# A change to a kernel

A Trainium2 kernel in raw Bass. Each change is traced through the code before it is run; then its result is given, and at the end why.

## The inputs

From the reference program:

~~~python
D_MODEL = 1024
BATCH = 1
SEQ = 256
DEPTH = 2
GRID_W = 64
CTX_LEN = 256
CHUNK = 128
Q_BLOCK = 128
RET_HEADS = 4
RET_DK = 32
RET_DV = 64
GLA_HEADS = 4
GLA_DK = 32
GLA_DV = 64
GLA_LOWRANK = 16
GLA_TAU = 16.0
DIFF_HEADS = 4
DIFF_DH = 64
ROPE_BASE = 10000.0
D_MIX = RET_HEADS * RET_DV + GLA_HEADS * GLA_DV + 2 * DIFF_HEADS * DIFF_DH
IN_WIDTHS = (RET_HEADS * RET_DK, RET_HEADS * RET_DK, RET_HEADS * RET_DV, RET_HEADS * RET_DV,
             GLA_HEADS * GLA_DK, GLA_HEADS * GLA_DK, GLA_HEADS * GLA_DV, GLA_HEADS * GLA_DV, GLA_LOWRANK,
             2 * DIFF_HEADS * DIFF_DH, 2 * DIFF_HEADS * DIFF_DH, 2 * DIFF_HEADS * DIFF_DH)
N_IN = 3088
N_EXPERTS = 64
TOP_K = 6
N_GROUPS = 8
TOPK_GROUPS = 4
D_EXPERT = 256
D_SHARED = 256
ROUTED_SCALE = 2.5
MOE_BLOCK = 128
EPS = 1e-6
kernel_name = 'hybrid_ret_gla_diffattn_moe_dit_block'
_drawn_inputs = setup_inputs
def setup_inputs(seed: int = 0) -> dict:
    key = jax.random.key(seed)
    ks = jax.random.split(key, 32)
    f32 = jnp.float32
    L, D = DEPTH, D_MODEL
    nrm = lambda k, shape, s: jax.random.normal(k, shape, f32) * s
    gamma = 1.0 - 2.0 ** (-5.0 - jnp.arange(RET_HEADS, dtype=f32))
    ret_logit0 = jnp.log(gamma) - jnp.log1p(-gamma)
    return {
        'x': nrm(ks[0], (BATCH, SEQ, D), 1.0),
        'c': nrm(ks[1], (BATCH, D), 1.0),
        'ctx': nrm(ks[2], (BATCH, CTX_LEN, D), 1.0),
        'c_ctx': nrm(ks[3], (D,), 1.0),
        'w_mod': nrm(ks[4], (L, D, 6 * D), 0.5 * D ** -0.5),
        'b_mod': nrm(ks[5], (L, 6 * D), 0.01),
        'g_pre_mix': 1.0 + nrm(ks[6], (L, D), 0.05),
        'g_post_mix': 1.0 + nrm(ks[7], (L, D), 0.05),
        'g_pre_ffn': 1.0 + nrm(ks[8], (L, D), 0.05),
        'g_post_ffn': 1.0 + nrm(ks[9], (L, D), 0.05),
        'w_in': nrm(ks[10], (L, D, N_IN), D ** -0.5),
        'w_out': nrm(ks[11], (L, D_MIX, D), D_MIX ** -0.5),
        'ret_decay_logit': ret_logit0[None, None, :] + nrm(ks[12], (L, 2, RET_HEADS), 0.1),
        'gla_w_gate': nrm(ks[13], (L, 2, GLA_LOWRANK, GLA_HEADS * GLA_DK), GLA_LOWRANK ** -0.5),
        'gla_b_gate': nrm(ks[14], (L, 2, GLA_HEADS * GLA_DK), 0.1),
        'gla_norm_g': 1.0 + nrm(ks[15], (L, GLA_DV), 0.05),
        'diff_lambda': nrm(ks[16], (L, 4, DIFF_DH), 0.1),
        'diff_norm_g': 1.0 + nrm(ks[17], (L, 2 * DIFF_DH), 0.05),
        'w_router': nrm(ks[18], (L, D, N_EXPERTS), D ** -0.5),
        'router_bias': nrm(ks[19], (L, N_EXPERTS), 0.01),
        'w_exp_gate': nrm(ks[20], (L, N_EXPERTS, D, D_EXPERT), D ** -0.5),
        'w_exp_up': nrm(ks[21], (L, N_EXPERTS, D, D_EXPERT), D ** -0.5),
        'w_exp_down': nrm(ks[22], (L, N_EXPERTS, D_EXPERT, D), D_EXPERT ** -0.5),
        'w_sh_gate': nrm(ks[23], (L, D, D_SHARED), D ** -0.5),
        'w_sh_up': nrm(ks[24], (L, D, D_SHARED), D ** -0.5),
        'w_sh_down': nrm(ks[25], (L, D_SHARED, D), D_SHARED ** -0.5),
    }
def setup_inputs(seed=0):
    import zlib
    import numpy as np
    out = dict(_drawn_inputs(seed))
    spreads = {}
    factors = {}
    for name, (base, spread) in spreads.items():
        noise = np.random.default_rng([zlib.crc32(name.encode()), seed]).standard_normal(out[name].shape)
        drawn = base * np.exp(spread * noise) if base else spread * noise
        out[name] = __import__('jax').numpy.asarray(drawn.astype(out[name].dtype))
    for name, factor in factors.items():
        out[name] = (out[name] * factor).astype(out[name].dtype)
    return out
~~~

## The kernel

This version passes the check below. Parts that the changes do not touch are left out, as marked.

~~~python
import math
from contextlib import ExitStack
import numpy as np
import concourse.bass as bass
from concourse import mybir
D = 1024
P = 128
KO = D // P
DEPTH = 2
SEQ = 256
CTX = 256
TOK = SEQ + CTX
TILES = TOK // P
GRID_W = 64
N_IN = 3088
NE = 64
TOPK = 6
# ... lines 18 to 21 left out
SLOTS = 64
SLOTW = 3 * KO * DE
NSLOT = 4
# ... lines 25 to 27 left out
GLA_SCALE = 32 ** -0.5
DIFF_SCALE = 64 ** -0.5
TAU = 16.0
# ... lines 31 to 36 stand in the diff
    n = tokens * TOPK // SLOTS
    return (n + NSLOT - 1) // NSLOT * NSLOT
def shape_constants():
# ... lines 40 to 43 left out
    def rope(dh):
        quarter, half = dh // 4, dh // 2
        dd = i % dh
        which, w = dd // half, dd % half
# ... lines 48 to 52 left out
        first = w < quarter
# ... lines 54 to 80 left out
    c["zero"] = np.zeros((P, 96), f)
    q = np.arange(SEQ)[None, None, :]
    k = (np.arange(2)[None, :, None] * P + i[:, None, None])
# ... lines 84 to 90 stand in the diff
for _k, _v in CONSTS.items():
    COFF[_k] = (_at, _v.shape[1])
    _at += _v.shape[1]
CWIDTH = _at
def hybrid_block(nc, x, c, ctx, c_ctx, w_mod, b_mod, g_pre_mix, g_post_mix, g_pre_ffn, g_post_ffn,
# ... lines 96 to 98 left out
    f32, u32, i32 = mybir.dt.float32, mybir.dt.uint32, mybir.dt.int32
    ALU, ACT, AX = mybir.AluOpType, mybir.ActivationFunctionType, mybir.AxisListType
    stack = ExitStack()
    sems = {}
    def sem(name):
        if name not in sems:
            sems[name] = stack.enter_context(nc.semaphore(name))
# ... lines 106 to 111 stand in the diff
        wreg = sb("wreg", 2 * SLOTW)
        qkreg = sb("qkreg", SLOTW)
        vreg = sb("vreg", SLOTW)
        areg = sb("areg", SLOTW)
        tmp = sb("tmp", 4096)
# ... lines 117 to 125 left out
        lamt = sb("lamt", DEPTH * 8)
# ... lines 127 to 129 left out
        mskt = sb("mskt", len(LEVELS) * P, mybir.dt.uint8)
        retc = sb("retc", DEPTH * 5 * 4)
        st = sb("st", 512)
# ... lines 133 to 142 stand in the diff
        ngt = sb("ngt", 1, i32, parts=1)
        eps = sb("eps", 1)
        bank = [stack.enter_context(nc.psum_tensor(f"bank{i}", [P, 512], f32)) for i in range(8)]
        def const(name, parts=P):
# ... lines 147 to 154 stand in the diff
        mixT = areg[:, 0:TILES * D].rearrange("p (k t) -> p k t", k=KO)
        slot = [wreg[:, 0:SLOTW], wreg[:, SLOTW:2 * SLOTW], qkreg[:, :], vreg[:, :]]
        qk = qkreg[:, :].rearrange("p (n t) -> p n t", t=TOK)
# ... lines 158 to 177 left out
        full = [sem(f"bank{i}_full") for i in range(8)]
        free = [sem(f"bank{i}_free") for i in range(8)]
        uses, where, turn = [0] * 8, {}, {"g": 0, "l": 0}
        pools = {"g": (0, 1, 2, 3, 4, 5), "l": (6, 7)}
        def bank_of(pe, key, pool="g"):
# ... lines 183 to 189 left out
        def done(ins, key):
            ins.then_inc(full[where[key][0]], 1)
        def product(eng, key):
            b, n = where[key]
            eng.wait_ge(full[b], n + 1)
            return bank[b]
        def release(ins, key):
            ins.then_inc(free[where[key][0]], 1)
        def taken(eng, key):
            b, n = where[key]
            eng.wait_ge(free[b], n + 1)
        def ge(eng, s, v):
            if not (isinstance(v, int) and v <= 0):
                eng.wait_ge(s, v)
        class Chain:
            def __init__(self, eng, name):
                self.eng, self.s, self.n = eng, sem(name), 0
            def __call__(self, ins):
                self.n += 1
                ins.then_inc(self.s, 1)
                self.eng.wait_ge(self.s, self.n)
            def mark(self, ins):
                self.n += 1
                ins.then_inc(self.s, 1)
            def wait(self):
                if self.n:
                    self.eng.wait_ge(self.s, self.n)
        BOOT_LOADS = 28
        def boot(eng):
            eng.wait_ge(sem("boot_loaded"), 16 * BOOT_LOADS)
        def last_use(l, i):
# ... lines 221 to 233 stand in the diff
            else:
                eng.wait_ge(sem(f"x_done{l - 1}"), t + 1)
        @block.tensor
        def _(pe):
            mm, tr = nc.tensor.matmul, nc.tensor.transpose
            boot(pe)
            pe.wait_ge(sem("cond_done"), 1)
            for l in range(DEPTH):
# ... lines 242 to 244 left out
                def loaded(i, n=1):
                    loads[i % 2] += 16 * n
                    pe.wait_ge(sem(f"w{l}_{i % 2}_loaded"), loads[i % 2])
# ... lines 248 to 250 left out
                for k in range(KO):
                    w = loaded(k).rearrange("p (j n k) -> p j n k", j=6, k=KO)
                    for j in range(6):
                        for o in range(KO):
                            at = (j * KO + o) * 2
# ... lines 256 to 457 left out
                def broadcast(j, s, key):
                    for half in range(2):
                        b = bank_of(pe, key + (half,))
                        for i in range(4):
                            last = mm(b[:, i * P:(i + 1) * P], mcol[:, j, half * 4 + i, s:s + 1].to_broadcast([P, P]),
                                      ident, start=True, stop=True)
# ... lines 464 to 509 left out
                done(last, ("rank", l))
                b = bank_of(pe, ("cnt", l))
                for t in range(nt):
# ... lines 513 to 519 stand in the diff
                done(mm(b[:, 0:NE], xcol.to_broadcast([NE, P]), const("exc_b", NE)[:, 0:NE], start=True, stop=True), ("xs", l))
                b = bank_of(pe, ("xe", l))
# ... lines 522 to 528 left out
                pe.wait_ge(sem(f"shared_h{l}"), 2)
                for t in range(nt):
                    for half in range(2):
                        b = bank_of(pe, ("sd", l, t, half))
                        for m in range(2):
                            last = mm(b[:, :], areg[:, 4096 + m * 512 + t * P:4096 + m * 512 + (t + 1) * P],
# ... lines 535 to 601 stand in the diff
        def _(sp):
            n = [0]
            def load(dst, src):
                n[0] += 1
                sp.dma_start(dst, src).then_inc(sem("boot_loaded"), 16)
# ... lines 607 to 626 left out
            for l in range(DEPTH):
# ... lines 628 to 642 left out
                for k in range(KO):
                    slot_free(k)
                    sp.dma_start(slot[k % 2], w_mod[l].rearrange("(p k) n -> p k n", k=KO)[:, k, :])\
                        .then_inc(sem(f"w{l}_{k % 2}_loaded"), 16)
                for i, (col, width) in enumerate(IN_LOADS):
                    slot_free(KO + i)
                    s = (KO + i) % 2
                    sp.dma_start(slot[s][:, 0:KO * width].rearrange("p (k n) -> p k n", k=KO),
                                 w_in[l].rearrange("(p k) n -> p k n", k=KO)[:, :, col:col + width])\
                        .then_inc(sem(f"w{l}_{s}_loaded"), 16)
                for half in range(2):
                    slot_free(13 + half)
                    s = (13 + half) % 2
                    sp.dma_start(slot[s][:, 0:4096].rearrange("p (k n) -> p k n", k=KO),
                                 w_out[l].rearrange("(p k) n -> p k n", k=KO)[:, :, half * 512:(half + 1) * 512])\
                        .then_inc(sem(f"w{l}_{s}_loaded"), 16)
                slot_free(15)
                for dst, src in ((slot[1][:, 0:2048], w_sh_gate[l].rearrange("(p k) n -> p (k n)", k=KO)),
                                 (slot[1][:, 2048:4096], w_sh_up[l].rearrange("(p k) n -> p (k n)", k=KO)),
                                 (slot[1][:, 4096:6144], w_sh_down[l].rearrange("(p m) n -> p (m n)", m=2))):
                    sp.dma_start(dst, src).then_inc(sem(f"w{l}_1_loaded"), 16)
                def expert(e, j):
# ... lines 665 to 671 stand in the diff
                sp.wait_ge(sem(f"h2_{l}"), nt)
                expert(2, 2)
# ... lines 674 to 677 left out
                with sp.Fori(1, HAND) as g:
                    for j in range(NSLOT):
                        sp.wait_ge(sem(f"down{l}"), (g - 1) * NSLOT + j + 1)
                        expert(g * NSLOT + j, j)
                sp.wait_ge(sem(f"routed{l}"), 1)
                ng = sp.value_load(ngt[0:1, 0:1], min_val=0, max_val=extra_blocks(nt * P) // NSLOT) + NE // NSLOT
                with sp.Fori(HAND, ng) as g:
                    for j in range(NSLOT):
                        e = sp.value_load(tab[0:1, bass.ds(g * NSLOT + j, 1)], min_val=0, max_val=NE - 1)
# ... lines 687 to 695 stand in the diff
            sp.wait_ge(sem("stored"), 32)
        @block.scalar
        def _(act):
            A = nc.scalar.activation
# ... lines 700 to 706 left out
            A(lamt[:, 4:8], lamt[:, 0:4], ACT.Exp).then_inc(sem("boot_exps"), 1)
            act.wait_ge(sem("boot_ready"), 1)
            for l in range(DEPTH):
                nt = nt_of(l)
                ntok = nt * P
                nx = extra_blocks(ntok)
                def copy(out_, in_, key, scale=1.0, func=ACT.Copy):
                    release(A(out_, in_, func, scale=scale), key)
                def root_mean_square(src, junk, s, name):
                    chain(A(junk, src, ACT.Square, accum_out=st[:, s:s + 1]))
                    A(st[:, s + 1:s + 2], st[:, s:s + 1], ACT.Sqrt, scale=1.0 / D, bias=eps[:, 0:1])\
                        .then_inc(sem(name), 1)
# ... lines 719 to 726 left out
                for t in range(TILES):
                    s = 0 if t < 2 else 1
                    for half in range(2):
                        key = ("t1", l, t, half)
                        b = product(act, key)
                        for i in range(4):
                            k = half * 4 + i
                            last = A(hT[:, k, t * P:(t + 1) * P], b[:, i * P:(i + 1) * P], ACT.Identity,
                                     scale=mcol[:, SC1, k, s:s + 1], bias=mcol[:, SH1, k, s:s + 1])
# ... lines 736 to 856 left out
                copy(rsc[:, 0:nt * NE], product(act, ("rt", l))[:, 0:nt * NE], ("rt", l), func=ACT.Sigmoid)
                for m in range(2):
# ... lines 859 to 902 stand in the diff
            TT, TS, STT = V.tensor_tensor, V.tensor_scalar, V.scalar_tensor_tensor
            link = Chain(dve, "dve_chain")
# ... lines 905 to 911 stand in the diff
            TS(small[:, 16:32], retl[:, :], 0.0, None, ALU.min)
            lp = tmp[:, 0:512].rearrange("p (n two a) -> p n two a", two=2, a=64)
            prod4 = tmp[:, 512:768].rearrange("p (n a) -> p n a", a=64)
            link(TT(prod4, lp[:, :, 0, :], lp[:, :, 1, :], ALU.mult))
            total(lamt[:, 0:4], prod4).then_inc(sem("boot_sums"), 1)
# ... lines 917 to 921 left out
            for l in range(DEPTH):
                TT(lamt[:, 8 + l:9 + l], e4[:, l, 1:2], e4[:, l, 0:1], ALU.subtract)
                TS(diffg[:, l * 128:(l + 1) * 128], diffg[:, l * 128:(l + 1) * 128], 1.0 - lam_init(l), None, ALU.mult)
                link(TT(r5[:, l, 0:2, :], zmin[:, l], lnz[:, l], ALU.subtract))
                TS(lamt[:, 8 + l:9 + l], lamt[:, 8 + l:9 + l], -lam_init(l), None, ALU.add)
# ... lines 927 to 939 stand in the diff
                    if t >= 2:
                        product(dve, ("t1", l, t - 2, 1))
# ... lines 942 to 956 left out
                for i, n in enumerate((RQ, RK, 4, 5, 6, 7, 8, 9, 10, 11)):
# ... lines 958 to 964 left out
                    TT(qk[:, n, 0:SEQ], qk[:, n, 0:SEQ], part, ALU.add).then_inc(sem(f"roped{l}"), 1)
                for t in range(TILES):
                    key = ("z", l, t)
                    dve.wait_ge(sem(f"lnz{l}"), t + 1)
                    b = product(dve, key)
                    a = 1024 + (t % 2) * 512
                    release(STT(la[:, t, :], b[:, 0:256], 0.0, tmp[:, a:a + 256], ALU.min, ALU.subtract), key)
                for h in range(4):
                    key = ("gs", l, "d", h)
                    b = product(dve, key)
                    release(STT(attd[:, h, 0:nt, :], b[:, 0:ntok].rearrange("p (t a) -> p t a", t=nt), 2.0,
                                ident.unsqueeze(1).to_broadcast([P, nt, P]), ALU.mult, ALU.mult), key)
# ... lines 977 to 1022 left out
                for h in range(4):
# ... lines 1024 to 1033 left out
                    for kt in range(TILES):
                        key = ("rs", l, h, kt)
                        b = product(dve, key)
                        if kt < 2:
                            ins = TT(ratt(h, kt), b[:, 0:SEQ], D4[:, kt, 1, :], ALU.mult)
                        else:
                            at = 1024 + (kt - 2) * 512
# ... lines 1041 to 1107 left out
                row = const("row")
# ... lines 1109 to 1146 left out
                n6 = nt * TOPK
# ... lines 1148 to 1155 left out
                w6, rk, xs, q6, lo = (small[:, 512 + 24 * i:512 + 24 * i + n6] for i in range(5))
# ... lines 1157 to 1161 left out
                for m in range(2):
                    taken(dve, ("sh", l, m, 0))
                    key = ("sh", l, m, 1)
                    b = product(dve, key)
                    ins = TT(areg[:, 4096 + m * 512:4096 + m * 512 + ntok], areg[:, 5120 + m * 512:5120 + m * 512 + ntok],
                             b[:, 0:ntok], ALU.mult)
                    release(ins, key)
                    taken(dve, key)
                    V.tensor_copy(lamt[:, 14:15], lamt[:, 8:9]).then_inc(sem(f"shared_h{l}"), 1)
                b = product(dve, ("rank", l))
                release(TT(PR4, OH, per(b[:, 0:nt * NE], NE).unsqueeze(2).to_broadcast(full4), ALU.mult), ("rank", l))
                taken(dve, ("rank", l))
                link(total(rk, PR3))
                b = product(dve, ("cnt", l))
                release(V.tensor_copy(small[0:NE, 1:2], b[0:NE, 0:1]), ("cnt", l))
# ... lines 1177 to 1187 left out
                TS(small[0:NE, 128:128 + nx], row[0:NE, 0:nx], small[0:NE, 2:3], None, ALU.is_ge).then_inc(sem(f"ended{l}"), 1)
                b = product(dve, ("nx", l))
                release(V.tensor_copy(small[0:1, 3:4], b[0:1, 0:1]), ("nx", l))
# ... lines 1191 to 1202 left out
                    link(STT(q6, rk, float(SLOTS * j), q6, ALU.is_ge, ALU.add))
                STT(lo, q6, -float(SLOTS), rk, ALU.mult, ALU.add)
                link(TT(xs, xs, q6, ALU.add))
# ... lines 1206 to 1261 stand in the diff
                for t in range(nt):
                    s = 0 if t < 2 else 1
                    dve.wait_ge(sem(f"rms4_{l}"), t + 1)
                    link(V.reciprocal(st[:, 40 + t:41 + t], st[:, 25 + 2 * t:26 + 2 * t]))
                    f = areg[:, t * D:(t + 1) * D]
                    link(STT(f, f, st[:, 40 + t:41 + t], qkreg[:, s * D:(s + 1) * D], ALU.mult, ALU.mult))
                    TT(Xt[:, t, :], Xt[:, t, :], f, ALU.add).then_inc(sem(f"x_done{l}"), 1)
# ... lines 1269 to 1280 stand in the diff
                for t in range(nt):
                    pool.wait_ge(sem(f"h2_{l}"), t + 1)
                    pool.dma_start(h2d[l][t * P:(t + 1) * P, :], tmp[:, (t % 2) * D:(t % 2 + 1) * D])\
                        .then_inc(sem(f"h2_stored{l}"), 16)
                    pool.wait_ge(sem(f"h2_stored{l}"), 16 * (t + 1))
                pool.wait_ge(sem(f"routed{l}"), 1)
# ... lines 1287 to 1323 stand in the diff
def kernel(**inputs):
    import concourse.bacc as bacc
    from concourse.bass_utils import run_bass_kernel_spmd
# ... lines 1327 to 1336 left out
~~~

## The check

Each version is built for the chip and then run in the instruction-level simulator with its race detector on. The run must end, and the outputs must be finite and agree with the reference within bounds. A version can fail by a data race, a semaphore race, a deadlock, NaN or inf, wrong values, a read of memory that it has not written, or a refusal by the build. The simulator fills memory that was never written with NaN and refuses most reads of bytes that still belong to an earlier tile. The race detector takes semaphore waits and drains, with what follows from them, as order. Queue order serves between TensorE's matmuls and transposes, except in the row-tile case below; on another engine it does not order a compute instruction's write after an earlier compute instruction's read, whatever the distance. It also counts as data races, when nothing orders them, two engines on one PSUM bank and 32-partition quadrant, reads included; two matmuls from different row tiles of one tiling mode into one bank and quadrant; and two Pool instructions in which different Q7 cores both read or both write the same 16 partitions, the cores being counted from each operand's start partition. A wait on an engine's compute instruction covers its earlier compute instructions. Most reads of SBUF or PSUM bytes last written under another tensor's name are refused, padding included.

## Change 1, to the kernel above

~~~diff
--- before.py
+++ after.py
@@ -31,6 +31,7 @@
 ROUTED_SCALE = 2.5
 IN_LOADS = ((0, 768), (768, 768), (1536, 528), (2064, 512), (2576, 512))
 BIG = 1e30
+ROUND = 2.0 ** 23
 def lam_init(layer):
     return 0.8 - 0.6 * math.exp(-0.3 * layer)
 def extra_blocks(tokens):
@@ -84,7 +85,6 @@
     c["dist"] = (q - k).reshape(P, 2 * SEQ).astype(f)
     c["row"] = np.broadcast_to(np.arange(P, dtype=f), (P, P))
     c["tok1"] = (np.arange(TILES)[None, :] * P + i[:, None] + 1).astype(f)
-    c["pad"] = np.stack([i + SEQ * (2 - l) + 1 for l in range(DEPTH)], 1).astype(f)
     return c, np.concatenate(masks, 1).astype(f)
 CONSTS, MASKS = shape_constants()
 COFF, _at = {}, 0
@@ -106,6 +106,8 @@
         return sems[name]
     def sb(name, width, dt=f32, parts=P):
         return stack.enter_context(nc.sbuf_tensor(name, [parts, width], dt))
+    def nt_of(l):
+        return TILES if l < DEPTH - 1 else 2
     with stack:
         X = sb("X", TILES * D)
         hreg = sb("hreg", TILES * D)
@@ -133,10 +135,9 @@
         glrT = areg[0:LOWRANK + 1, 6144 - TOK:6144]
         rsc = hreg[:, 3072:4096]
         small = tmp[:, 3448:4096]
-        idx = sb("idx", NE + extra_blocks(TOK) + NSLOT, u32)
-        wsl = sb("wsl", NE + extra_blocks(TOK) + NSLOT)
-        idxb = sb("idxb", NSLOT, u32)
-        wb = sb("wb", NSLOT)
+        idx = sb("idx", (NE + extra_blocks(TOK) + NSLOT) // 2, u32)
+        idxb = sb("idxb", 2, u32)
+        back = sb("back", TILES * TOPK, u32)
         ei8 = sb("ei8", TILES * 8, u32)
         gi8 = sb("gi8", TILES * 8, u32)
         tab = sb("tab", NE + extra_blocks(TOK), i32, parts=1)
@@ -147,8 +148,15 @@
             at, w = COFF[name]
             return cst[0:parts, at:at + w]
         ident = const("ident")
-        h2d = [nc.dram_tensor(f"h2_rows{l}", (SEQ * (2 - l) + SLOTS, D), f32).ap() for l in range(DEPTH)]
-        accd = [nc.dram_tensor(f"acc_rows{l}", (SEQ * (2 - l) + SLOTS, D), f32).ap() for l in range(DEPTH)]
+        h2d = [nc.dram_tensor(f"h2_rows{l}", (nt_of(l) * P, D), f32).ap() for l in range(DEPTH)]
+        yd = [nc.dram_tensor(f"expert_rows{l}", ((NE + extra_blocks(nt_of(l) * P)) * SLOTS, D), f32).ap()
+              for l in range(DEPTH)]
+        xgb = [hreg[:, i * D:(i + 1) * D] for i in range(2)]
+        xTb = [hreg[:, (2 + i) * D:(3 + i) * D] for i in range(2)]
+        yb = [tmp[:, i * 512:(i + 1) * 512] for i in range(NSLOT)]
+        silub, hidb, hidTb = ([tmp[:, at + i * P:at + (i + 1) * P] for i in range(2)] for at in (2048, 2304, 2560))
+        NBACK = 8
+        backb = [(vreg[:, i * D:(i + 1) * D] if i < 6 else qkreg[:, (i - 4) * D:(i - 3) * D]) for i in range(NBACK)]
         Xt = X[:, :].rearrange("p (t d) -> p t d", t=TILES)
         hT = hreg[:, :].rearrange("p (k t) -> p k t", k=KO)
         mix = hreg[:, :].rearrange("p (t d) -> p t d", t=TILES)
@@ -221,13 +229,8 @@
             return {8: ("v", l, 0, 3), 9: ("v", l, 1, 3), 10: ("qk", l, DQ + 3), 11: ("qk", l, DK + 3),
                     12: ("v", l, 2, 3), 13: ("m", l, 0, nt_of(l) - 1)}[i]
         block = stack.enter_context(nc.Block())
-        def nt_of(l):
-            return TILES if l < DEPTH - 1 else 2
         def streams(l):
             return (0, 1) if l < DEPTH - 1 else (0,)
-        def shared_stored(eng, l):
-            for par in range(2):
-                eng.wait_ge(sem(f"sh_stored{l}_{par}"), 16 * nt_of(l) // 2)
         def x_ready(eng, l, t):
             if l == 0:
                 boot(eng)
@@ -513,7 +516,7 @@
                     last = mm(b[0:NE, 0:1], msk[:, t * NE:(t + 1) * NE], const("ones")[:, 0:1], start=(t == 0), stop=(t == nt - 1))
                 done(last, ("cnt", l))
                 nx = extra_blocks(ntok)
-                nbt = NE + nx + NSLOT
+                npr = (NE + nx + NSLOT) // 2
                 xcol = small[0:NE, 0:1]
                 pe.wait_ge(sem(f"xcol{l}"), 1)
                 b = bank_of(pe, ("xs", l))
@@ -535,67 +538,73 @@
                                       wd[:, m, half * 512:(half + 1) * 512], start=(m == 0), stop=(m == 1))
                         done(last, ("sd", l, t, half))
                 b = bank_of(pe, ("slot", l), "l")
-                Lh = hreg[:, 1536:3072].rearrange("p (n s) -> p n s", s=SLOTS)
-                for t in range(nt):
-                    pe.wait_ge(sem(f"onehots{l}"), t + 1)
-                    Hh = tmp[:, 2048:2048 + TOPK * 2 * nbt].rearrange("p (k a) -> p k a", k=TOPK)
-                    for k in range(TOPK):
-                        last = mm(b[0:SLOTS, 0:2 * nbt], Lh[:, t * TOPK + k, :], Hh[:, k, :],
-                                  start=(t == 0 and k == 0), stop=(t == nt - 1 and k == TOPK - 1))
-                    if t < nt - 1:
-                        last.then_inc(sem(f"slots_used{l}"), 1)
-                    else:
-                        done(last, ("slot", l))
+                Lh = hreg[:, 0:nt * TOPK * P].rearrange("p (n s) -> p n s", s=P)
+                Hh = tmp[:, 2048:2048 + nt * TOPK * npr].rearrange("p (n a) -> p n a", a=npr)
+                pe.wait_ge(sem(f"onehots{l}"), 1)
+                for i in range(nt * TOPK):
+                    last = mm(b[:, 0:npr], Lh[:, i, :], Hh[:, i, :], start=(i == 0), stop=(i == nt * TOPK - 1))
+                done(last, ("slot", l))
                 for i in range(8):
                     pe.wait_ge(free[i], uses[i])
                 pe.wait_ge(sem(f"routed{l}"), 1)
                 ng = pe.value_load(ngt[0:1, 0:1], min_val=0, max_val=nx // NSLOT) + NE // NSLOT
-                def tokens_T(b, par):
-                    ge(pe, sem(f"gathered{l}_{par}"), (b + 2 - par) * 8)
-                    ge(pe, sem(f"xT_copied{l}"), b - 1)
-                    xg = hreg[0:SLOTS, par * D:(par + 1) * D].rearrange("p (n k) -> p n k", k=KO)
-                    mm(bank[par][:, 0:SLOTS], xg[:, :, 0], ident[0:SLOTS, 0:SLOTS], start=True, stop=True)
+                def tokens_T(q, par):
+                    ge(pe, sem(f"gathered{l}_{par}"), (q + 2 - par) * 8)
+                    ge(pe, sem(f"xT0_copied{l}"), q)
+                    ge(pe, sem(f"xT1_copied{l}"), q)
+                    xg = xgb[par].rearrange("p (n k) -> p n k", k=KO)
+                    mm(bank[0][:, 0:P], xg[:, :, 0], ident, start=True, stop=True)
                     for k in range(1, KO):
-                        last = tr(bank[par][:, k * SLOTS:(k + 1) * SLOTS], xg[:, :, k], ident[0:SLOTS, 0:SLOTS])
+                        last = tr(bank[k // 4][:, k % 4 * P:(k % 4 + 1) * P], xg[:, :, k], ident)
                     last.then_inc(sem(f"xT{l}"), 1)
-                def gate_up(b, g, j):
-                    pe.wait_ge(sem(f"we{l}_{j}_loaded"), (g + 1) * 48)
-                    ge(pe, sem(f"xT_copied{l}"), b + 1)
-                    ge(pe, sem(f"hidden{l}"), b - 1)
-                    w = slot[j][:, 0:4096].rearrange("p (w k n m) -> p w k n m", w=2, k=KO, m=2)
-                    xT = hreg[:, 2048 + (j % 2) * 512:2560 + (j % 2) * 512].rearrange("p (k s) -> p k s", k=KO)
-                    for a in range(2):
+                def gate_up(b, j, ks):
+                    w = slot[j][:, 0:4096].rearrange("p (a k n) -> p a k n", a=2, k=KO)
+                    xT = xTb[j // 2].rearrange("p (k s) -> p k s", k=KO)[:, :, j % 2 * SLOTS:(j % 2 + 1) * SLOTS]
+                    for k in ks:
                         for m in range(2):
-                            for k in range(KO):
-                                last = mm(bank[2 + j % 2][:, (a * 2 + m) * SLOTS:(a * 2 + m + 1) * SLOTS],
-                                          w[:, a, k, :, m], xT[:, k, :], start=(k == 0), stop=(k == KO - 1))
-                    last.then_inc(sem(f"gate_up{l}"), 1)
+                            last = mm(bank[2 + j % 2][m * SLOTS:(m + 1) * SLOTS, 0:2 * P].rearrange("p (a n) -> p a n", a=2),
+                                      xT[:, k, :], w[:, :, k, m * P:(m + 1) * P], start=(k == 0), stop=(k == KO - 1))
+                    return last
+                def hidden_T(b, j):
+                    ge(pe, sem(f"hidden{l}"), b + 1)
+                    ge(pe, sem(f"hidT_copied{l}"), b - 1)
+                    mm(bank[4 + j % 2][:, 0:P], hidb[j % 2], ident, start=True, stop=True).then_inc(sem(f"hidT{l}"), 1)
                 def down(b, j):
-                    ge(pe, sem(f"hidden{l}"), b + 1)
-                    ge(pe, sem(f"y0_out{l}"), b - 1)
-                    ge(pe, sem(f"y1_out{l}"), b - 1)
+                    ge(pe, sem(f"hidT_copied{l}"), b + 1)
+                    ge(pe, sem(f"y_out{l}"), b - 1)
                     w = slot[j][:, 4096:6144].rearrange("p (m n) -> p m n", m=2)
-                    hid = hreg[:, 3072 + (j % 2) * 128:3200 + (j % 2) * 128]
-                    for half in range(2):
-                        for m in range(2):
-                            last = mm(bank[4 + 2 * (j % 2) + half][0:SLOTS, :], hid[:, m * SLOTS:(m + 1) * SLOTS],
+                    for m in range(2):
+                        for half in range(2):
+                            last = mm(bank[6 + j % 2][half * SLOTS:(half + 1) * SLOTS, :], hidTb[j % 2][:, m * SLOTS:(m + 1) * SLOTS],
                                       w[:, m, half * 512:(half + 1) * 512], start=(m == 0), stop=(m == 1))
                     last.then_inc(sem(f"down{l}"), 1)
                 def group(g):
                     for j in range(NSLOT):
                         b = g * NSLOT + j
-                        tokens_T(b + 1, (j + 1) % 2)
-                        gate_up(b, g, j)
-                        if not (isinstance(b, int) and b == 0):
+                        first = isinstance(b, int) and b == 0
+                        if j % 2:
+                            tokens_T(g * 2 + (j + 1) // 2, (j + 1) // 2 % 2)
+                        pe.wait_ge(sem(f"we{l}_{j}_loaded"), (g + 1) * 48)
+                        if j % 2 == 0:
+                            ge(pe, sem(f"xT0_copied{l}"), g * 2 + j // 2 + 1)
+                            ge(pe, sem(f"xT1_copied{l}"), g * 2 + j // 2 + 1)
+                        ge(pe, sem(f"hidden{l}"), b - 1)
+                        gate_up(b, j, range(KO // 2))
+                        if not first:
+                            hidden_T(b - 1, (j - 1) % NSLOT)
+                        gate_up(b, j, range(KO // 2, KO)).then_inc(sem(f"gate_up{l}"), 1)
+                        if not first:
                             down(b - 1, (j - 1) % NSLOT)
                 tokens_T(0, 0)
                 group(0)
                 with pe.Fori(1, ng) as g:
                     group(g)
+                hidden_T(ng * NSLOT - 1, NSLOT - 1)
                 down(ng * NSLOT - 1, NSLOT - 1)
-                pe.wait_ge(sem(f"y0_out{l}"), ng * NSLOT)
-                pe.wait_ge(sem(f"y1_out{l}"), ng * NSLOT)
-                pe.wait_ge(sem(f"xT_copied{l}"), ng * NSLOT + 1)
+                pe.wait_ge(sem(f"y_out{l}"), ng * NSLOT)
+                pe.wait_ge(sem(f"hidT_copied{l}"), ng * NSLOT)
+                pe.wait_ge(sem(f"xT0_copied{l}"), ng * 2 + 1)
+                pe.wait_ge(sem(f"xT1_copied{l}"), ng * 2 + 1)
                 for s in streams(l):
                     broadcast(GT2, s, ("bc", l, GT2, s))
         @block.sync
@@ -665,7 +674,7 @@
                     for at, w in ((0, w_exp_gate), (2048, w_exp_up)):
                         sp.dma_start(slot[j][:, at:at + 2048], w[l, bass.ds(e, 1)].rearrange("o (p k) n -> p (o k n)", k=KO))\
                             .then_inc(sem(f"we{l}_{j}_loaded"), 16)
-                    sp.dma_start(slot[j][:, 4096:6144], w_exp_down[l, bass.ds(e, 1)].rearrange("o (p m) n -> p (o m n)", m=2))\
+                    sp.dma_start(slot[j][:, 4096:6144].rearrange("p (m n) -> p m n", m=2), w_exp_down[l, bass.ds(e, 1)].rearrange("o (m p) n -> p (o m) n", m=2))\
                         .then_inc(sem(f"we{l}_{j}_loaded"), 16)
                 product(sp, ("m", l, 1, nt - 1))
                 expert(0, 0)
@@ -687,9 +696,6 @@
                         sp.wait_ge(sem(f"down{l}"), (g - 1) * NSLOT + j + 1)
                         expert(e, j)
                 ng_prev = ng
-                sp.wait_ge(sem(f"scattered{l}"), ng * NSLOT * 16)
-                sp.dma_start(areg[:, 0:nt * D].rearrange("p (t d) -> p t d", t=nt),
-                             accd[l][0:nt * P, :].rearrange("(t p) d -> p t d", p=P)).then_inc(sem(f"sums{l}"), 16)
             for t in range(2):
                 sp.wait_ge(sem(f"x_done{DEPTH - 1}"), t + 1)
                 sp.dma_start(out[0, t * P:(t + 1) * P, :], Xt[:, t, :]).then_inc(sem("stored"), 16)
@@ -859,44 +865,45 @@
                     key = ("sh", l, m, 0)
                     copy(areg[:, 5120 + m * 512:5120 + m * 512 + ntok], product(act, key)[:, 0:ntok], key, func=ACT.Silu)
                 for t in range(nt):
-                    act.wait_ge(sem(f"h2_stored{l}"), 16 * nt)
-                    if t >= 2:
-                        act.wait_ge(sem(f"sh_stored{l}_{t % 2}"), 16 * (t // 2))
                     for half in range(2):
                         key = ("sd", l, t, half)
-                        copy(tmp[:, (t % 2) * D + half * 512:(t % 2) * D + (half + 1) * 512], product(act, key)[:, :], key)
+                        copy(areg[:, t * D + half * 512:t * D + (half + 1) * 512], product(act, key)[:, :], key)
                     taken(act, ("sd", l, t, 1))
-                    act.dma_start(accd[l][t * P:(t + 1) * P, :], tmp[:, (t % 2) * D:(t % 2 + 1) * D])\
-                        .then_inc(sem(f"sh_stored{l}_{t % 2}"), 16)
-                shared_stored(act, l)
+                act.wait_ge(sem(f"h2_stored{l}"), 16 * nt)
                 act.wait_ge(sem(f"routed{l}"), 1)
                 ng = act.value_load(ngt[0:1, 0:1], min_val=0, max_val=nx // NSLOT) + NE // NSLOT
+                def copy_T(q, par):
+                    ge(act, sem(f"xT{l}"), q + 1)
+                    ge(act, sem(f"gate_up{l}"), 2 * q - 2)
+                    A(xTb[par][:, 0:512], bank[0][:, :], ACT.Copy).then_inc(sem(f"xT0_copied{l}"), 1)
                 def gate(b, j):
                     act.wait_ge(sem(f"gate_up{l}"), b + 1)
                     ge(act, sem(f"hidden{l}"), b - 1)
-                    A(hreg[:, 3328 + (j % 2) * 128:3456 + (j % 2) * 128], bank[2 + j % 2][:, 0:2 * SLOTS], ACT.Silu)\
-                        .then_inc(sem(f"gated{l}"), 1)
-                def y_out(b, j):
-                    ge(act, sem(f"down{l}"), b + 1)
-                    ge(act, sem(f"scattered{l}"), (b - 1) * 16)
-                    ge(act, sem(f"picked{l}"), 2 * (b + 1))
-                    A(tmp[0:SLOTS, (j % 2) * D:(j % 2) * D + 512], bank[4 + 2 * (j % 2)][0:SLOTS, :], ACT.Copy,
-                      scale=wb[0:SLOTS, j:j + 1]).then_inc(sem(f"y0_out{l}"), 1)
+                    A(silub[j % 2], bank[2 + j % 2][:, 0:P], ACT.Silu).then_inc(sem(f"gated{l}"), 1)
+                def store(b, j):
+                    ge(act, sem(f"y_out{l}"), b + 1)
+                    for half in range(2):
+                        act.dma_start(yd[l][bass.ds(b * SLOTS, SLOTS), half * 512:(half + 1) * 512],
+                                      yb[j][half * SLOTS:(half + 1) * SLOTS, :]).then_inc(sem(f"y_stored{l}_{j}"), 16)
                 def group(g):
                     for j in range(NSLOT):
                         b = g * NSLOT + j
+                        if j % 2:
+                            copy_T(g * 2 + (j + 1) // 2, (j + 1) // 2 % 2)
                         gate(b, j)
                         if not (isinstance(b, int) and b == 0):
-                            y_out(b - 1, (j - 1) % NSLOT)
+                            store(b - 1, (j - 1) % NSLOT)
+                copy_T(0, 0)
                 group(0)
                 with act.Fori(1, ng) as g:
                     group(g)
-                y_out(ng * NSLOT - 1, NSLOT - 1)
+                store(ng * NSLOT - 1, NSLOT - 1)
+                act.wait_ge(sem(f"down{l}"), ng * NSLOT)
                 for s in streams(l):
                     read_row(qkreg[:, s * D:(s + 1) * D], ("bc", l, GT2, s))
-                act.wait_ge(sem(f"sums{l}"), 16)
-                for t in range(nt):
-                    root_mean_square(areg[:, t * D:(t + 1) * D], tmp[:, 3072:4096], 24 + 2 * t, f"rms4_{l}")
+                for t in range(nt):
+                    act.wait_ge(sem(f"summed{l}"), t + 1)
+                    root_mean_square(areg[:, t * D:(t + 1) * D], tmp[:, 2048:3072], 24 + 2 * t, f"rms4_{l}")
         @block.vector
         def _(dve):
             V = nc.vector
@@ -905,7 +912,6 @@
             def total(out_, in_):
                 return V.tensor_reduce(out_, in_, AX.X, ALU.add)
             V.memset(eps[:, :], EPS)
-            V.memset(areg[0:SLOTS, 0:D], 0.0).then_inc(sem("zeroed"), 1)
             boot(dve)
             V.tensor_copy(mskt[:, :], hreg[:, 0:len(LEVELS) * P])
             STT(small[:, 0:16], retl[:, :], -1.0, retl[:, :], ALU.mult, ALU.min)
@@ -927,13 +933,12 @@
                 TS(r5[:, l, 2, :], r5[:, l, 1, :], -1.0, None, ALU.mult)
                 last = TS(r5[:, l, 3:5, :], r5[:, l, 0:2, :], float(SEQ), None, ALU.mult)
             link(last)
-            dve.wait_ge(sem("padded"), 16 * 2 * DEPTH)
             V.tensor_copy(lamt[:, 12:13], lamt[:, 8:9]).then_inc(sem("boot_ready"), 1)
             for l in range(DEPTH):
                 nt = nt_of(l)
                 ntok = nt * P
                 nx = extra_blocks(ntok)
-                nbt = NE + nx + NSLOT
+                npr = (NE + nx + NSLOT) // 2
                 def normalised(t):
                     dve.wait_ge(sem(f"rms1_{l}"), t + 1)
                     link(V.reciprocal(st[:, 32 + t:33 + t], st[:, 2 * t + 1:2 * t + 2]))
@@ -1206,56 +1211,74 @@
                 link(STT(per(xs, TOPK), per(xs, TOPK), float(NE - 1), e6, ALU.add, ALU.subtract))
                 link(STT(xs, q6, 0.0, xs, ALU.is_gt, ALU.mult))
                 link(TT(per(xs, TOPK), per(xs, TOPK), e6, ALU.add))
-                Lh = hreg[:, 1536:1536 + n6 * SLOTS].rearrange("p (n s) -> p n s", s=SLOTS)
-                TT(Lh, row[:, 0:SLOTS].unsqueeze(1).to_broadcast([P, n6, SLOTS]), lo.unsqueeze(2).to_broadcast([P, n6, SLOTS]),
-                   ALU.is_equal)
-                Hh = tmp[:, 2048:2048 + TOPK * 2 * nbt].rearrange("p (k a) -> p k a", k=TOPK)
-                for t in range(nt):
-                    if t:
-                        dve.wait_ge(sem(f"slots_used{l}"), t)
-                    shape = [P, TOPK, nbt]
-                    link(TT(Hh[:, :, 0:nbt], row[:, 0:nbt].unsqueeze(1).to_broadcast(shape),
-                            xs[:, t * TOPK:(t + 1) * TOPK].unsqueeze(2).to_broadcast(shape), ALU.is_equal))
-                    link(TT(Hh[:, :, nbt:2 * nbt], Hh[:, :, 0:nbt],
-                            w6[:, t * TOPK:(t + 1) * TOPK].unsqueeze(2).to_broadcast(shape), ALU.mult))
-                    TS(Hh[:, :, 0:nbt], Hh[:, :, 0:nbt], const("tok1")[:, t:t + 1], None, ALU.mult)\
-                        .then_inc(sem(f"onehots{l}"), 1)
+                link(STT(rk, xs, float(SLOTS), lo, ALU.mult, ALU.add))
+                V.tensor_copy(back[:, 0:n6], rk)
+                link(TS(q6, xs, 0.5, -0.25, ALU.mult, ALU.add))
+                link(TS(q6, q6, ROUND, None, ALU.add))
+                link(TS(q6, q6, -ROUND, None, ALU.add))
+                link(STT(lo, q6, -2.0 * SLOTS, rk, ALU.mult, ALU.add))
+                Lh = hreg[:, 0:n6 * P].rearrange("p (n s) -> p n s", s=P)
+                TT(Lh, row[:, :].unsqueeze(1).to_broadcast([P, n6, P]), lo.unsqueeze(2).to_broadcast([P, n6, P]), ALU.is_equal)
+                Hh = tmp[:, 2048:2048 + n6 * npr]
+                H3 = Hh.rearrange("p (n a) -> p n a", a=npr)
+                link(TT(H3, row[:, 0:npr].unsqueeze(1).to_broadcast([P, n6, npr]), q6.unsqueeze(2).to_broadcast([P, n6, npr]),
+                        ALU.is_equal))
+                H4 = Hh.rearrange("p (t a) -> p t a", t=nt)
+                TT(H4, H4, const("tok1")[:, 0:nt].unsqueeze(2).to_broadcast([P, nt, TOPK * npr]), ALU.mult)\
+                    .then_inc(sem(f"onehots{l}"), 1)
                 key = ("slot", l)
                 b = product(dve, key)
-                link(TS(rsc[0:SLOTS, 512:512 + nbt], b[0:SLOTS, 0:nbt], 0.0, const("pad")[0:SLOTS, l:l + 1], ALU.is_equal, ALU.mult))
-                link(STT(rsc[0:SLOTS, 640:640 + nbt], b[0:SLOTS, 0:nbt], -1.0, rsc[0:SLOTS, 512:512 + nbt], ALU.add, ALU.add))
-                release(V.tensor_copy(wsl[0:SLOTS, 0:nbt], b[0:SLOTS, nbt:2 * nbt]), key)
-                V.tensor_copy(idx[0:SLOTS, 0:nbt], rsc[0:SLOTS, 640:640 + nbt]).then_inc(sem(f"routed{l}"), 1)
+                link(TS(rsc[:, 512:512 + npr], b[:, 0:npr], -1.0, 0.0, ALU.add, ALU.max))
+                release(V.tensor_copy(idx[:, 0:npr], rsc[:, 512:512 + npr]), key)
+                taken(dve, key)
+                V.tensor_copy(lamt[:, 14:15], lamt[:, 8:9]).then_inc(sem(f"routed{l}"), 1)
                 dve.wait_ge(sem(f"routed{l}"), 1)
-                shared_stored(dve, l)
+                dve.wait_ge(sem(f"h2_stored{l}"), 16 * nt)
                 ng = dve.value_load(ngt[0:1, 0:1], min_val=0, max_val=nx // NSLOT) + NE // NSLOT
-                def copy_T(b, par):
-                    ge(dve, sem(f"xT{l}"), b + 1)
-                    ge(dve, sem(f"gate_up{l}"), b - 1)
-                    V.tensor_copy(hreg[:, 2048 + par * 512:2560 + par * 512], bank[par][:, :]).then_inc(sem(f"xT_copied{l}"), 1)
+                def copy_T(q, par):
+                    ge(dve, sem(f"xT{l}"), q + 1)
+                    ge(dve, sem(f"gate_up{l}"), 2 * q - 2)
+                    V.tensor_copy(xTb[par][:, 512:1024], bank[1][:, :]).then_inc(sem(f"xT1_copied{l}"), 1)
                 def hidden(b, j):
                     ge(dve, sem(f"gated{l}"), b + 1)
+                    ge(dve, sem(f"hidT{l}"), b - 1)
+                    TT(hidb[j % 2], silub[j % 2], bank[2 + j % 2][:, P:2 * P], ALU.mult).then_inc(sem(f"hidden{l}"), 1)
+                def hidden_T(b, j):
+                    ge(dve, sem(f"hidT{l}"), b + 1)
                     ge(dve, sem(f"down{l}"), b - 1)
-                    TT(hreg[:, 3072 + (j % 2) * 128:3200 + (j % 2) * 128], hreg[:, 3328 + (j % 2) * 128:3456 + (j % 2) * 128],
-                       bank[2 + j % 2][:, 2 * SLOTS:4 * SLOTS], ALU.mult).then_inc(sem(f"hidden{l}"), 1)
-                def y_out(b, j):
+                    V.tensor_copy(hidTb[j % 2], bank[4 + j % 2][:, 0:P]).then_inc(sem(f"hidT_copied{l}"), 1)
+                def y_out(b, g, j):
                     ge(dve, sem(f"down{l}"), b + 1)
-                    ge(dve, sem(f"scattered{l}"), (b - 1) * 16)
-                    ge(dve, sem(f"picked{l}"), 2 * (b + 1))
-                    TS(tmp[0:SLOTS, (j % 2) * D + 512:(j % 2 + 1) * D], bank[5 + 2 * (j % 2)][0:SLOTS, :],
-                       wb[0:SLOTS, j:j + 1], None, ALU.mult).then_inc(sem(f"y1_out{l}"), 1)
+                    ge(dve, sem(f"y_stored{l}_{j}"), g * 32)
+                    V.tensor_copy(yb[j], bank[6 + j % 2][:, :]).then_inc(sem(f"y_out{l}"), 1)
                 def group(g):
                     for j in range(NSLOT):
                         b = g * NSLOT + j
-                        copy_T(b + 1, (j + 1) % 2)
+                        first = isinstance(b, int) and b == 0
+                        if j % 2:
+                            copy_T(g * 2 + (j + 1) // 2, (j + 1) // 2 % 2)
+                        if not first:
+                            hidden_T(b - 1, (j - 1) % NSLOT)
                         hidden(b, j)
-                        if not (isinstance(b, int) and b == 0):
-                            y_out(b - 1, (j - 1) % NSLOT)
+                        if not first:
+                            y_out(b - 1, g if j else g - 1, (j - 1) % NSLOT)
                 copy_T(0, 0)
                 group(0)
                 with dve.Fori(1, ng) as g:
                     group(g)
-                y_out(ng * NSLOT - 1, NSLOT - 1)
+                hidden_T(ng * NSLOT - 1, NSLOT - 1)
+                y_out(ng * NSLOT - 1, ng - 1, NSLOT - 1)
+                for t in range(nt):
+                    taken(dve, ("sd", l, t, 0))
+                    taken(dve, ("sd", l, t, 1))
+                    for k in range(TOPK):
+                        i = t * TOPK + k
+                        dve.wait_ge(sem(f"back{l}_{i % NBACK}"), 16 * (i // NBACK + 1))
+                        f = areg[:, t * D:(t + 1) * D]
+                        ins = STT(f, backb[i % NBACK], w6[:, i:i + 1], f, ALU.mult, ALU.add)
+                        link(ins)
+                        V.tensor_copy(lamt[:, 14:15], lamt[:, 8:9]).then_inc(sem(f"added{l}"), 1)
+                    V.tensor_copy(lamt[:, 14:15], lamt[:, 8:9]).then_inc(sem(f"summed{l}"), 1)
                 for s in streams(l):
                     taken(dve, ("bc", l, GT2, s, 0))
                     taken(dve, ("bc", l, GT2, s, 1))
@@ -1269,12 +1292,6 @@
         @block.gpsimd
         def _(pool):
             G = nc.gpsimd
-            pool.wait_ge(sem("zeroed"), 1)
-            for l in range(DEPTH):
-                n = nt_of(l) * P
-                for dst in (h2d[l], accd[l]):
-                    pool.dma_start(dst[n:n + SLOTS, :], areg[0:SLOTS, 0:D]).then_inc(sem("padded"), 16)
-            pool.wait_ge(sem("padded"), 16 * 2 * DEPTH)
             for l in range(DEPTH):
                 nt = nt_of(l)
                 nx = extra_blocks(nt * P)
@@ -1287,37 +1304,31 @@
                 ng = pool.value_load(ngt[0:1, 0:1], min_val=0, max_val=nx // NSLOT) + NE // NSLOT
                 def waited():
                     pool.sem_inc(sem(f"turns{l}"), 1)
-                def gather(b, j):
-                    G.tensor_copy(wb[0:SLOTS, j:j + 1], wsl[0:SLOTS, bass.ds(b, 1)]).then_inc(sem(f"picked{l}"), 1)
-                    G.tensor_copy(idxb[0:SLOTS, j:j + 1], idx[0:SLOTS, bass.ds(b, 1)]).then_inc(sem(f"picked{l}"), 1)
-                    ge(pool, sem(f"picked{l}"), 2 * (b + 1))
-                    ge(pool, sem(f"xT{l}"), b - 1)
+                def gather(q, par):
+                    ge(pool, sem(f"xT{l}"), q - 1)
+                    G.tensor_copy(idxb[:, par:par + 1], idx[:, bass.ds(q, 1)]).then_inc(sem(f"picked{l}"), 1)
+                    ge(pool, sem(f"picked{l}"), q + 1)
                     waited()
-                    par = j % 2
-                    G.indirect_dma_start(hreg[0:SLOTS, par * D:(par + 1) * D], None, h2d[l],
-                                         bass.IndirectOffsetOnAxis(ap=idxb[0:SLOTS, j:j + 1], axis=0))\
+                    G.indirect_dma_start(xgb[par], None, h2d[l], bass.IndirectOffsetOnAxis(ap=idxb[:, par:par + 1], axis=0))\
                         .then_inc(sem(f"gathered{l}_{par}"), 16)
-                def scatter(b, j):
-                    ge(pool, sem(f"y0_out{l}"), b + 1)
-                    ge(pool, sem(f"y1_out{l}"), b + 1)
-                    ge(pool, sem(f"scattered{l}"), b * 16)
-                    waited()
-                    par = j % 2
-                    G.indirect_dma_start(accd[l], bass.IndirectOffsetOnAxis(ap=idxb[0:SLOTS, j:j + 1], axis=0),
-                                         tmp[0:SLOTS, par * D:(par + 1) * D], None, compute_op=ALU.add)\
-                        .then_inc(sem(f"scattered{l}"), 16)
-                def group(g):
-                    for j in range(NSLOT):
-                        b = g * NSLOT + j
-                        gather(b + 1, (j + 1) % NSLOT)
-                        if not (isinstance(b, int) and b == 0):
-                            scatter(b - 1, (j - 1) % NSLOT)
                 gather(0, 0)
-                shared_stored(pool, l)
-                group(0)
+                gather(1, 1)
                 with pool.Fori(1, ng) as g:
-                    group(g)
-                scatter(ng * NSLOT - 1, NSLOT - 1)
+                    for par in range(2):
+                        gather(g * 2 + par, par)
+                for par in range(2):
+                    gather(ng * 2 + par, par)
+                for j in range(NSLOT):
+                    pool.wait_ge(sem(f"y_stored{l}_{j}"), ng * 32)
+                for par in range(2):
+                    pool.wait_ge(sem(f"gathered{l}_{par}"), (ng + 1) * 16)
+                pool.wait_ge(sem(f"down{l}"), ng * NSLOT)
+                waited()
+                for i in range(nt * TOPK):
+                    if i >= NBACK:
+                        pool.wait_ge(sem(f"added{l}"), i - NBACK + 1)
+                    G.indirect_dma_start(backb[i % NBACK], None, yd[l], bass.IndirectOffsetOnAxis(ap=back[:, i:i + 1], axis=0))\
+                        .then_inc(sem(f"back{l}_{i % NBACK}"), 16)
 _INS = ['x', 'c', 'ctx', 'c_ctx', 'w_mod', 'b_mod', 'g_pre_mix', 'g_post_mix', 'g_pre_ffn', 'g_post_ffn', 'w_in',
         'w_out', 'ret_decay_logit', 'gla_w_gate', 'gla_b_gate', 'gla_norm_g', 'diff_lambda', 'diff_norm_g',
         'w_router', 'router_bias', 'w_exp_gate', 'w_exp_up', 'w_exp_down', 'w_sh_gate', 'w_sh_up', 'w_sh_down']
~~~

### Trace

1. Hunks in order.
- Constants: `ROUND` added, `pad` dropped, `nt_of` moved up.
- SBUF: `idx` halves to 128 partitions by pair columns, `idxb` has width 2, `back` is new, `wsl` and `wb` go.
- Views: `yd` replaces `accd`. `xgb` is hreg 0:2048 and `xTb` is hreg 2048:4096. `yb` is tmp 0:2048, and `silub`, `hidb`, `hidTb` fill tmp 2048:2816. `backb` is vreg 0:6144 plus qkreg 2048:4096.
- PE: slot matmul with `Lh` in hreg from 0. `tokens_T` uses banks 0 and 1, `gate_up` 2 and 3, `hidden_T` 4 and 5, `down` 6 and 7.
- SP: down weights are laid out `(m p)`, and the `sums` load goes.
- ACT: the `sd` copies now go to areg; `copy_T`, `store` and the `summed` wait are new.
- DVE: the boot memset and `padded` wait go; new one-hots, `hidden_T`, `y_out` and a weighted sum.
- Pool: pair gathers, then gathers from `yd`.

2. Sizes. `extra_blocks(512)` = 48 and `extra_blocks(256)` = 24, so npr = 58 and 46. `idx` has 58 columns. The largest q gathered is `ng*2+1` with ng ≤ 28, which gives 57 and fits; layer 1 gives 45 < 46. `yd` has 112·64 rows, and the last store starts at b = 111. `Hh` ends at 2048+24·58 = 3440, below `small` at 3448. `Lh` ends at 3072, where `rsc` starts.

3. Pair arithmetic. `rk` = xs·64+lo. `q6` = xs/2 − 0.25, rounded by adding 2^23.
- xs = 1 gives 0.25, which rounds to 0; xs = 2 gives 0.75, which rounds to 1; xs = 3 gives 1.25, which rounds to 1.
- xs = 0 gives −0.25. The sum 2^23 − 0.25 lies below 2^23, where the spacing is 0.5. It is a tie between 2^23 − 0.5 (mantissa 2^24 − 1, odd) and 2^23 (even), so round-to-even gives 0.
- `lo` = rk − 128·q6 lies in 0..127. Empty slots take `max(-1, 0)` = row 0, which is written.

4. New DVE neighbours in routing. `V.tensor_copy(back…, rk)` only reads `rk`, and the next `link` covers it. The write to `q6` follows linked reads of it. The unlinked write of `Lh` is covered by the `onehots` increment on a later DVE instruction. Are earlier readers of hreg 0:1536 finished? The definitions of `msk` and `PR4` are left out. The printed `("rank", l)` and `("sh", l, m, 1)` products cover PE's earlier reads, since DVE waits on them first.

5. The `sd` copies into areg, layer 0. They write areg 0:4096, and PE reads areg 4096:5120, which is disjoint. The mix reads of `mixT` by PE precede the `sd` matmuls, and `product(act, key)` covers them. DVE's sum waits on `taken(dve, ("sd", l, t, h))` before reading.

6. Banks 0 and 1. The first `mm` writes bank 0 columns 0:128, and the transposes fill k = 1..3 in bank 0 and k = 4..7 in bank 1. `tokens_T(q)` waits for both copy counts ≥ q, so pair q−1 has left both banks. The `gathered` thresholds are q=0 → 16, q=1 → 16, q=2 → 32, matching one gather per parity per two pairs. ACT reads only bank 0 and DVE only bank 1. Both `copy_T` wait for `gate_up` ≥ 2q−2, which covers blocks 2q−4 and 2q−3, the readers of `xTb[par]`.

7. `gate_up` into bank 2 or 3. Group m=0 writes partitions 0:64 and m=1 writes 64:128, each with `start=(k == 0)`. The Trainium skill, "PSUM — Partial Sum Buffer", states that a first matmul clears bits only on the quadrants it writes, so the two groups are independent. K = 128, so there are no row tiles. `hidden` ≥ b−1 frees the bank from block b−2, and it covers ACT's read through `gated`. DVE reads the bank after `gated` ≥ b+1, so the two readers never overlap. `hidden_T` in between uses a different bank. After the transpose, column m·64+s of `hidTb` holds hidden index m·128+p, matching `(m p)`.

8. Banks 4 to 7. PE's `hidden_T(b)` waits `hidT_copied` ≥ b−1. `down(b)` waits `hidT_copied` ≥ b+1 and `y_out` ≥ b−1. DVE's `hidden(b)` waits `hidT` ≥ b−1, and its `hidden_T(b)` waits `down` ≥ b−1. ACT's `gate` waits `hidden` ≥ b−1 before rewriting `silub`. Trip b=1 runs: PE `tokens_T(1)`, `gate_up` first half, `hidden_T(0)` (needs hidden 1, issued in DVE trip 0), second half, `down(0)` (needs DVE `hidden_T(0)`, issued after `copy_T(1)`, which needs xT ≥ 2, already given). No cycle forms.

9. Stores. `y_out(b, g, j)` waits `y_stored{j}` ≥ 32g, the full count of both DMAs of each earlier trip. For b−1 = 3 at g=1, j=0, the argument is g−1 = 0, which is correct. The next store on that semaphore needs this `y_out` first, so thresholds are whole counts. The first `yb` write follows `h2_stored` ≥ 16·nt on DVE.

10. Pool gathers. `gather(q)` rewrites `idxb[par]` and `xgb[par]` after `xT` ≥ q−1. That increment follows PE's wait on gather q−2's completion and PE's reads. PE makes ng·2+1 increments, and the last gather needs ng·2, which is met. The final wait `(ng+1)*16` counts 1+(ng−1)+1 gathers per parity. `xgb` overwrites `Lh` after `routed`, which follows the `slot` product. Does the dropped `scattered` chain lose ordering of `xT` increments? Each wait names a single PE count.

11. Back gathers. `backb` 0..5 overlay slot 3 and `backb` 6, 7 overlay qkreg 2048:4096 in slot 2. Pool waits `down` ≥ ng·4, which covers PE's last weight reads. SP's loads of those slots were awaited by PE through `we…_loaded`. ACT's `read_row` writes qkreg 0:2048 after its own `down` wait, disjoint from 2048:4096. Reuse waits `added` ≥ i−7, raised after the linked STT. The source is all of `yd[l]`, and only ng·4 blocks are written. The indexed rows lie in blocks below ng·4 if the left-out count lines are right; those lines are unchanged. Whether the simulator inspects the whole source tensor, the Trainium skill does not say.

12. The repeated writes of `lamt[:, 14:15]`. Within a tile each `added` copy is followed by an STT with `link`, which covers it. At k = 5 the `added` copy is followed directly by the `summed` copy to the same element with no wait. Both are writes of the same value on one engine. The check denies queue order for a write after an earlier read, not after a write, and no reader of that element is printed. This is a residual risk only.

13. The next layer and the rms step. `root_mean_square` waits `summed` ≥ t+1. Its junk region tmp 2048:3072 was last used before the final `down` and `y_out`, which `summed` covers. `w6` at tmp 3960 onward stays intact through the loop. Layer 1's writes to vreg and qkreg follow `x_done`, which comes after the sums on DVE. The removed `padded` wait guarded the DMAs that filled the pad rows, and those DMAs are gone too.

14. Weighing. No step led to a certain fault. The riskiest new access is the gather into `backb` over live weight slots, closed by `pool.wait_ge(sem(f"down{l}"), ng * NSLOT)` together with the `y_stored` waits. The remaining doubts are the partly written `yd` source, the back-to-back `lamt` writes, and builder acceptance of register-indexed stores on ACT. The forecast is a pass.

Verdict before the run: it passes the check (chance of passing: 57 in 100).

### Result

The version failed with a data race.

~~~text
RaceCondition: Single-core race (core 0)
WRITE(lamt) without proper synchronization with prior op WRITE(lamt) which is DVE instruction #722, but this WRITE is only synchronized with DVE instructions through #721.
Prior Instruction I-6804 : DVE TensorCopy wait:S[dve_chain]>=166 out=[dt.float32@lamt_set+14:[[16, 128], [1, 1]]] in=[dt.float32@lamt_set+8:[[16, 128], [1, 1]]]  update:S[added0]++1
Current Instruction I-6805 : DVE TensorCopy out=[dt.float32@lamt_set+14:[[16, 128], [1, 1]]] in=[dt.float32@lamt_set+8:[[16, 128], [1, 1]]]  update:S[summed0]++1
~~~

## Trying a fix

Step 12 found this fault and set it aside as a residual risk. DVE instruction #722 is the `added0` copy at k = 5; the `summed0` copy rewrites `lamt[:, 14:15]` with only #721 covered, the `STT` that `link` awaited. The second write needs a wait on `added{l}`.

~~~diff
--- before.py
+++ after.py
@@ -1279,4 +1279,5 @@
                         link(ins)
                         V.tensor_copy(lamt[:, 14:15], lamt[:, 8:9]).then_inc(sem(f"added{l}"), 1)
+                    dve.wait_ge(sem(f"added{l}"), (t + 1) * TOPK)
                     V.tensor_copy(lamt[:, 14:15], lamt[:, 8:9]).then_inc(sem(f"summed{l}"), 1)
                 for s in streams(l):
~~~

Tile t has raised `added{l}` exactly (t + 1) * TOPK times by then, so the wait is met and covers #722. The next tile's first `added` copy follows a linked `STT`, which covers the `summed` copy. No increment comes without an order after the wait. The remaining risk is what the stop hid: the later tiles, layer 1 and the output values, above all the transposes that alone fill bank 1. A pass is likelier than not. Chance of passing: 82 in 100.

The patched version passed the check.

The run confirms that the wait closes the race and that the later tiles, layer 1 and the values hold; the patched version was not run on a chip. The wait puts the two writes in order. It changes no stored value, since both copies store `lamt[:, 8:9]`. Another place to mend is ScalarE's wait: with `added` at `(t + 1) * TOPK` there, the `summed` copy could go.

## Why change 1 failed

The deciding rule is in the check's description: semaphore waits and drains, with what follows from them, count as order, and queue order serves between TensorE's matmuls and transposes, except in the row-tile case, so two VectorE writes of one element need a wait or a drain between them. Before the change the sum loop and its copies did not exist, and the two `shared_h` copies were separated by `taken(dve, key)` on a later VectorE instruction. Both copies store `lamt[:, 8:9]`, so either order leaves the same bytes.

The trace in hindsight. Step 12 found the exact pair and dismissed it: "The check denies queue order for a write after an earlier read, not after a write". That closed the step on the absence of a rule. The write-after-read sentence was taken as a complete list without testing it against what the check accepts as order.

The pair stands on every schedule, once per tile. The equal values and "no reader of that element is printed" bear on the chip, not on the detector.

Step 14 then stated "No step led to a certain fault" and ranked this pair as a remaining doubt, when it was certain. Its other two doubts, the partly written `yd` and the register-indexed stores on ACT, did not stop the patched version, which leaves both as they were. The sizes and semaphore counts in steps 2, 6, 9 and 10 recount correctly.

To carry over. When a change adds dummy VectorE copies into a shared scratch element only to raise semaphores, check each such write against the previous write of that element, above all at loop exits. The race detector needs a wait from which that write's completion follows, such as a wait on that write or on a later VectorE compute instruction, or a drain, even when both writes store the same value. The same holds for any two VectorE writes of one element, dummy or not.
